# Earlier preparation of the first Strassen-Winograd FFN pair: new order for the second token tile's chunks, gate sums and weight sums moved forward, x1 stored sooner

A Trainium2 kernel in raw Bass, reviewed for correctness before it was run.

## The reference

~~~python
import jax, jax.numpy as jnp
from jax import lax
import numpy as np
D_MODEL = 2048
BATCH = 1
SEQ = 256
DEPTH = 1
MLA_HEADS = 16
MLA_QK_DIM = 128
MLA_V_DIM = 128
MLA_Q_RANK = 512
MLA_KV_RANK = 256
IDX_HEADS = 16
IDX_DIM = 64
IDX_TOPK_MAX = 256
Q_BLOCK = 128
GLA_HEADS = 4
GLA_KEY_DIM = D_MODEL // 2
GLA_VAL_DIM = D_MODEL
GLA_GATE_RANK = 16
GLA_GATE_TAU = 16.0
GLA_CHUNK = 64
FFN_HIDDEN = -(-8 * D_MODEL // (3 * 256)) * 256
N_MIXERS = 2
DEEPNORM_ALPHA = (2 * DEPTH) ** 0.25
DEEPNORM_BETA = (8 * DEPTH) ** -0.25
NORM_EPS = 1e-5
kernel_name = "hybrid_dsa_gla_deepnorm"
def _rms_norm(x, g):
    xf = x.astype(jnp.float32)
    y = xf * lax.rsqrt(jnp.mean(xf * xf, axis=-1, keepdims=True) + NORM_EPS)
    return (y * g.astype(jnp.float32)).astype(x.dtype)
def _layer_norm(x, g, b):
    xf = x.astype(jnp.float32)
    mu = jnp.mean(xf, axis=-1, keepdims=True)
    var = jnp.mean(jnp.square(xf - mu), axis=-1, keepdims=True)
    y = (xf - mu) * lax.rsqrt(var + NORM_EPS)
    return (y * g.astype(jnp.float32) + b.astype(jnp.float32)).astype(x.dtype)
def _swiglu(x, w_gate, w_up, w_down):
    return (jax.nn.silu(x @ w_gate) * (x @ w_up)) @ w_down
def _dsa_mixer(x, w_in, q_norm, kv_norm, w_uq, w_qidx, w_uk, w_uv, w_out):
    B, S, _ = x.shape
    topk = min(IDX_TOPK_MAX, S // 4)
    n_blocks = S // Q_BLOCK
    proj = x @ w_in
    c_q, c_kv, k_idx, w_idx = jnp.split(
        proj, [MLA_Q_RANK, MLA_Q_RANK + MLA_KV_RANK, MLA_Q_RANK + MLA_KV_RANK + IDX_DIM], axis=-1)
    c_q = _rms_norm(c_q, q_norm)
    c_kv = _rms_norm(c_kv, kv_norm)
    key_pos = jnp.arange(S)
    w_scale = IDX_HEADS ** -0.5
    d_scale = IDX_DIM ** -0.5
    attn_scale = MLA_QK_DIM ** -0.5
    def block(i):
        start = i * Q_BLOCK
        q_pos = start + jnp.arange(Q_BLOCK)
        cq = lax.dynamic_slice_in_dim(c_q, start, Q_BLOCK, axis=1)
        wq = lax.dynamic_slice_in_dim(w_idx, start, Q_BLOCK, axis=1)
        q_i = (cq @ w_qidx).reshape(B, Q_BLOCK, IDX_HEADS, IDX_DIM)
        logits = jnp.einsum('bqhd,bsd->bqhs', q_i, k_idx).astype(jnp.float32) * d_scale
        score = jnp.einsum('bqh,bqhs->bqs', wq.astype(jnp.float32) * w_scale, jax.nn.relu(logits))
        causal = key_pos[None, :] <= q_pos[:, None]
        score = jnp.where(causal[None], score, -jnp.inf)
        _, sel = lax.top_k(score, topk)
        valid = sel <= q_pos[None, :, None]
        kv_sel = jax.vmap(lambda c, ix: c[ix])(c_kv, sel)
        q = (cq @ w_uq).reshape(B, Q_BLOCK, MLA_HEADS, MLA_QK_DIM)
        q_lat = jnp.einsum('bqhd,hdr->bqhr', q, w_uk)
        s = jnp.einsum('bqhr,bqkr->bqhk', q_lat, kv_sel).astype(jnp.float32) * attn_scale
        s = jnp.where(valid[:, :, None, :], s, -jnp.inf)
        p = jax.nn.softmax(s, axis=-1).astype(x.dtype)
        o_lat = jnp.einsum('bqhk,bqkr->bqhr', p, kv_sel)
        return jnp.einsum('bqhr,hrv->bqhv', o_lat, w_uv)
    o = lax.map(block, jnp.arange(n_blocks))
    o = o.transpose(1, 0, 2, 3, 4).reshape(B, S, MLA_HEADS * MLA_V_DIM)
    return o @ w_out
def _gla_mixer(x, w_in, w_gk_up, b_gk, head_norm, w_out):
    B, S, _ = x.shape
    H = GLA_HEADS
    dk = GLA_KEY_DIM // H
    dv = GLA_VAL_DIM // H
    C = GLA_CHUNK
    n = S // C
    proj = x @ w_in
    q, k, v, r, g_lr = jnp.split(
        proj, [GLA_KEY_DIM, 2 * GLA_KEY_DIM, 2 * GLA_KEY_DIM + GLA_VAL_DIM,
               2 * GLA_KEY_DIM + 2 * GLA_VAL_DIM], axis=-1)
    log_a = jax.nn.log_sigmoid((g_lr @ w_gk_up + b_gk).astype(jnp.float32)) / GLA_GATE_TAU
    def to_chunks(t, d):
        return t.astype(jnp.float32).reshape(B, n, C, H, d).transpose(1, 0, 3, 2, 4)
    qc = to_chunks(q, dk) * (dk ** -0.5)
    kc = to_chunks(k, dk)
    vc = to_chunks(v, dv)
    gc = to_chunks(log_a, dk)
    tri = jnp.tril(jnp.ones((C, C), dtype=bool))
    def step(state, inp):
        qi, ki, vi, gi = inp
        b = jnp.cumsum(gi, axis=2)
        b_last = b[:, :, -1:, :]
        q_e = qi * jnp.exp(b)
        k_e = ki * jnp.exp(-b)
        intra = jnp.where(tri, jnp.einsum('bhik,bhjk->bhij', q_e, k_e), 0.0)
        o = jnp.einsum('bhik,bhkv->bhiv', q_e, state) + jnp.einsum('bhij,bhjv->bhiv', intra, vi)
        k_dec = ki * jnp.exp(b_last - b)
        state = jnp.exp(b_last[:, :, 0, :])[..., None] * state + jnp.einsum('bhjk,bhjv->bhkv', k_dec, vi)
        return state, o
    state0 = jnp.zeros((B, H, dk, dv), jnp.float32)
    _, o = lax.scan(step, state0, (qc, kc, vc, gc))
    o = o.transpose(1, 0, 3, 2, 4).reshape(B, S, H, dv)
    o = _rms_norm(o, head_norm).reshape(B, S, GLA_VAL_DIM).astype(x.dtype)
    return (o * jax.nn.silu(r)) @ w_out
def setup_inputs(seed: int = 0) -> dict:
    key = jax.random.key(seed)
    ks = iter(jax.random.split(key, 64))
    def nrm(shape, scale):
        return jax.random.normal(next(ks), shape, jnp.float32) * scale
    def gain(n):
        return 1.0 + nrm((n,), 0.02)
    D, F = D_MODEL, FFN_HIDDEN
    beta = DEEPNORM_BETA
    inp = {"x": nrm((BATCH, SEQ, D), 1.0)}
    inp["l0_w_in"] = nrm((D, MLA_Q_RANK + MLA_KV_RANK + IDX_DIM + IDX_HEADS), D ** -0.5)
    inp["l0_q_norm"] = gain(MLA_Q_RANK)
    inp["l0_kv_norm"] = gain(MLA_KV_RANK)
    inp["l0_w_uq"] = nrm((MLA_Q_RANK, MLA_HEADS * MLA_QK_DIM), MLA_Q_RANK ** -0.5)
    inp["l0_w_qidx"] = nrm((MLA_Q_RANK, IDX_HEADS * IDX_DIM), MLA_Q_RANK ** -0.5)
    inp["l0_w_uk"] = nrm((MLA_HEADS, MLA_QK_DIM, MLA_KV_RANK), MLA_KV_RANK ** -0.5)
    inp["l0_w_uv"] = nrm((MLA_HEADS, MLA_KV_RANK, MLA_V_DIM), MLA_KV_RANK ** -0.5)
    inp["l0_w_out"] = nrm((MLA_HEADS * MLA_V_DIM, D), beta * (MLA_HEADS * MLA_V_DIM) ** -0.5)
    inp["l0_ln1_g"] = gain(D)
    inp["l0_ln1_b"] = nrm((D,), 0.02)
    inp["l0_ffn_gate"] = nrm((D, F), D ** -0.5)
    inp["l0_ffn_up"] = nrm((D, F), D ** -0.5)
    inp["l0_ffn_down"] = nrm((F, D), beta * F ** -0.5)
    inp["l0_ln2_g"] = gain(D)
    inp["l0_ln2_b"] = nrm((D,), 0.02)
    inp["l1_w_in"] = nrm((D, 2 * GLA_KEY_DIM + 2 * GLA_VAL_DIM + GLA_GATE_RANK), D ** -0.5)
    inp["l1_w_gk_up"] = nrm((GLA_GATE_RANK, GLA_KEY_DIM), GLA_GATE_RANK ** -0.5)
    inp["l1_b_gk"] = nrm((GLA_KEY_DIM,), 0.1)
    inp["l1_head_norm"] = gain(GLA_VAL_DIM // GLA_HEADS)
    inp["l1_w_out"] = nrm((GLA_VAL_DIM, D), beta * GLA_VAL_DIM ** -0.5)
    inp["l1_ln1_g"] = gain(D)
    inp["l1_ln1_b"] = nrm((D,), 0.02)
    inp["l1_ffn_gate"] = nrm((D, F), D ** -0.5)
    inp["l1_ffn_up"] = nrm((D, F), D ** -0.5)
    inp["l1_ffn_down"] = nrm((F, D), beta * F ** -0.5)
    inp["l1_ln2_g"] = gain(D)
    inp["l1_ln2_b"] = nrm((D,), 0.02)
    return inp
def reference(x,
              l0_w_in, l0_q_norm, l0_kv_norm, l0_w_uq, l0_w_qidx, l0_w_uk, l0_w_uv, l0_w_out,
              l0_ln1_g, l0_ln1_b, l0_ffn_gate, l0_ffn_up, l0_ffn_down, l0_ln2_g, l0_ln2_b,
              l1_w_in, l1_w_gk_up, l1_b_gk, l1_head_norm, l1_w_out,
              l1_ln1_g, l1_ln1_b, l1_ffn_gate, l1_ffn_up, l1_ffn_down, l1_ln2_g, l1_ln2_b):
    layers = (
        ((l0_w_in, l0_q_norm, l0_kv_norm, l0_w_uq, l0_w_qidx, l0_w_uk, l0_w_uv, l0_w_out),
         (l0_ln1_g, l0_ln1_b, l0_ffn_gate, l0_ffn_up, l0_ffn_down, l0_ln2_g, l0_ln2_b)),
        ((l1_w_in, l1_w_gk_up, l1_b_gk, l1_head_norm, l1_w_out),
         (l1_ln1_g, l1_ln1_b, l1_ffn_gate, l1_ffn_up, l1_ffn_down, l1_ln2_g, l1_ln2_b)),
    )
    for i in range(DEPTH):
        mix_p, (ln1_g, ln1_b, w_gate, w_up, w_down, ln2_g, ln2_b) = layers[i]
        if i % N_MIXERS == 0:
            m = _dsa_mixer(x, *mix_p)
        else:
            m = _gla_mixer(x, *mix_p)
        x = _layer_norm(DEEPNORM_ALPHA * x + m, ln1_g, ln1_b)
        x = _layer_norm(DEEPNORM_ALPHA * x + _swiglu(x, w_gate, w_up, w_down), ln2_g, ln2_b)
    return x
_drawn_inputs = setup_inputs
def setup_inputs(seed=0):
    import zlib
    import numpy as np
    out = dict(_drawn_inputs(seed))
    spreads = {}
    factors = {'l0_q_norm': 5.219,
     'l0_kv_norm': 8.0,
     'l0_ln1_g': 2.674,
     'l0_ln1_b': 2.734,
     'l0_ln2_g': 2.791,
     'l0_ln2_b': 2.75}
    for name, (base, spread) in spreads.items():
        noise = np.random.default_rng([zlib.crc32(name.encode()), seed]).standard_normal(out[name].shape)
        drawn = base * np.exp(spread * noise) if base else spread * noise
        out[name] = __import__('jax').numpy.asarray(drawn.astype(out[name].dtype))
    for name, factor in factors.items():
        out[name] = (out[name] * factor).astype(out[name].dtype)
    return out
~~~

## The kernel before

This version passed the check below.

Parts that the change does not touch are left out, as marked.

~~~python
from contextlib import ExitStack
import numpy as np
import concourse.bass as bass
from concourse import mybir
F32 = mybir.dt.float32
F32R = mybir.dt.float32r
ACT = mybir.ActivationFunctionType
ALU = mybir.AluOpType
AX = mybir.AxisListType
P = 128
D = 2048
S = 256
TOK = S // P
KD = D // P
Q_RANK = 512
KV_RANK = 256
IDX_DIM = 64
IDX_HEADS = 16
HEADS = 16
HD = 128
TOPK = min(256, S // 4)
FFN = 5632
KF = FFN // P
ALPHA = 2.0 ** 0.25
EPS = 1e-5
ATTN_SCALE = HD ** -0.5
IDX_SCALE = (IDX_HEADS ** -0.5) * (IDX_DIM ** -0.5)
W_IN = Q_RANK + KV_RANK + IDX_DIM + IDX_HEADS
KQ = Q_RANK // P
KV = KV_RANK // P
GH = 4
GROUPS = HEADS // GH
KEYS = S + P
MASKED = 1e30
NOT_CAUSAL = -3.0e38
TAKEN = -3.4e38
NOT_TAKEN = -3.2e38
RAW_ELEMS = 2048
HALF = RAW_ELEMS // 2
RING = 4
IN_COLS = S + W_IN
IN_SLOTS = 7
IN_RING = 3
IN_HELD = 6
IN_CUT = S + Q_RANK
IN_EARLY = 2
HIGH_FIRST = 4
IN_SPLITS = KD + HIGH_FIRST
WARM = 4
TURN_AT = 2
TURN_OUT = (4, 5, 6, 7)
R_QIDX = IN_SPLITS // 2
R_GROUP = 12
R_OUT = R_GROUP + 2 * GROUPS
R_FFN = R_OUT + KD
R_DOWN = R_FFN + 2 * KF
POOL_NORM = HEADS - GH
EARLY = 6
TILE_AFTER = (6, 10)
PIECE_OF = {s: s + EARLY for s in range(4 * GROUPS - EARLY)}
MORE = range(2 * R_GROUP + 4, 2 * R_GROUP + 8)
SPLIT_OF = {s: 2 * R_GROUP + 10 + s for s in range(10)}
SPLIT_OF.update({13: 2 * R_OUT + 4, 15: 2 * R_OUT + 5, 17: 2 * R_OUT + 6, 18: 2 * R_OUT + 7})
RELU = 3
CHUNKS = D // 512
LAST_PARTS = ((0, 0, 512), (1, 0, 512), (2, 0, 256), (2, 256, 512))
GC = 512
COL_GROUPS = D // GC
OUT_K = HALF // GC
OUT_HALVES = KD // OUT_K
M_PIECE = (1, 1, 2, 2)
M_PER_GROUP = sum(M_PIECE)
M_GROUP = 4
M_OUT = M_GROUP + GROUPS * M_PER_GROUP
M_DOWN = M_OUT + COL_GROUPS
def first_bank(s):
    g, j = divmod(s, 4)
    return M_GROUP + M_PER_GROUP * g + sum(M_PIECE[:j])
FC = 2 * P
TILES = FFN // FC
TILE_HALVES = KD // 2
GU_EARLY = 5
T1_CHUNKS = (2, 3, 0, 1)
T1_HALVES = (4, 5, 6, 7, 0, 1, 2, 3)
USED_FFN = KD - 1 + (OUT_HALVES - 1) * COL_GROUPS
USED_DOWN = USED_FFN + 3 + (TILE_HALVES - 1) * (TILES - 1)
PAIRS = TILES // 2
BLOCKS = 3
PAIR_K = 2 * BLOCKS
PLAIN = (KD - PAIR_K) // 2
PLAIN_SLOTS = 4
P1, P5, P6, P7, P2, P3, P4 = range(7)
def ffn_sequence():
    steps = []
    for p in range(1, PAIRS):
        for product, end in zip((P1, P5, P6, P7), range(1, PLAIN)):
            steps += [(p, "two", product), (p, "third", product), (p - 1, "second", end)]
        steps += [(p, part, product) for product in (P2, P3) for part in ("two", "third")]
        steps += [(p, "first", 0), (p, "two", P4), (p, "third", P4)]
# ... lines 100 to 102 left out
FFN_STEPS = ffn_sequence()
HID_AT = 1
LAST_HID_AT = 4
BLOCK_MOVES = 4 * 16
V_FFN = 2 * R_FFN
HALVES_1 = TILE_HALVES - PLAIN + 1
V_PAIRS = V_FFN + TILE_HALVES + HALVES_1
V_DOWN = V_PAIRS + len(FFN_STEPS)
V_OF = {step: V_PAIRS + n for n, step in enumerate(FFN_STEPS)}
FFN_ENDS = tuple(sorted([V_OF[p, "second", PLAIN - 1] for p in range(PAIRS)]
                        + [V_OF[p, "first", PLAIN - 1] for p in range(1, PAIRS)]))
USED_PAIRS = USED_FFN + 3 + HALVES_1
Q_FACTOR = ("a11", "s1", "s2", "s3", "a12", "s4", "a22")
DOWN_QUADS = (0, 2, 4, 6, 8, 10, 12)
DOWN_PAIRS = 2
# ... lines 118 to 120 left out
Q_BLOCK = (B11, B21, B11, B22, B12, B11, B21)
Q_SUM = {2: T1, 4: T3, 5: T2, 6: T4}
PRODUCTS = 7
FOLDS = 8
REST = ((18, 19), (20, 21)), ((14, 15), (16, 17), (18, 19), (20, 21))
# ... lines 126 to 151 left out
DOWN_SLOTS, DOWN_UNITS = down_plan()
RING_BLOCKS = 2 * RING
LAST_LATE = RING
LAST_TURN = 5
LAST_HID = 13
# ... lines 157 to 168 left out
PLACES, BEFORE = ring_places()
FREED = {v: min(w for w in BEFORE if BEFORE[w] >= v) for v in range(V_PAIRS, V_DOWN)}
SLOT_FIRST = tuple(min(u for u, unit in enumerate(DOWN_UNITS) if unit[1] == b) for b in range(len(DOWN_SLOTS)))
SLOT_LAST = tuple(max(u for u, unit in enumerate(DOWN_UNITS) if unit[1] == b) for b in range(len(DOWN_SLOTS)))
LAST_OF = tuple(max(u for u, unit in enumerate(DOWN_UNITS) if unit[0] == pair and unit[4][0] == "plain"
                    and unit[4][2] == col) for pair in range(DOWN_PAIRS) for col in range(2))
FIRST_REST = tuple(min(u for u, unit in enumerate(DOWN_UNITS) if unit[0] == pair
                       and DOWN_SLOTS[unit[1]][1] == f"n{col + 1}") for pair in range(DOWN_PAIRS) for col in range(2))
LAST_PRODUCT = tuple(max(u for u, unit in enumerate(DOWN_UNITS) if unit[0] == pair and unit[4][0] == "product")
                     for pair in range(DOWN_PAIRS))
PAIR_FIRST = (0, FIRST_REST[1] + 2 * len(REST[0]))
FIRST_N2 = tuple(min(u for u, unit in enumerate(DOWN_UNITS) if unit[0] == 1 and unit[4][0] == kind and unit[4][2] == n)
                 for kind, n in (("product", 3), ("plain", 1)))
AFTER_IN = {R_QIDX: IN_SPLITS - 3, R_QIDX + 1: IN_SPLITS - 2, R_QIDX + 2: IN_SPLITS, R_QIDX + 3: IN_SPLITS}
# ... lines 183 to 188 left out
def layer_kernel(nc, a):
    ctx = ExitStack()
    with ctx:
        def sb(name, shape, dt=F32):
            return ctx.enter_context(nc.sbuf_tensor(name, shape, dt))
        def sem(name):
            return ctx.enter_context(nc.semaphore(name))
# ... lines 196 to 256 left out
        PROJ = Q_RANK + KV_RANK + 2 * IDX_DIM + IDX_HEADS
# ... lines 258 to 290 left out
        acc = ctx.enter_context(nc.psum_tensor("acc", [P, 4, 512], F32))
        tp = ctx.enter_context(nc.psum_tensor("tp", [P, 4, 512], F32))
# ... lines 293 to 361 left out
        blocks_out = nc.dram_tensor("hid_blocks", (P, 4, 8 * 32), F32, kind="Internal").ap()
# ... lines 363 to 425 left out
        def two(p, block):
            return (quad_1[:, 0:2, :] if p == 1 else raw[:, 2:4, :])[:, :, block * GC:(block + 1) * GC]
        def third(p, block):
            return (quad_1[:, 2, :] if p == 1 else third_raw[:])[:, block * GC:(block + 1) * GC]
        def part_full(kind):
# ... lines 431 to 470 left out
        def _(sp):
# ... lines 472 to 487 left out
            for g in range(GROUPS):
# ... lines 489 to 491 left out
                if g == 0:
                    sp.dma_start(xn[:], a["x"].rearrange("(t p) d -> p t d", p=P)).then_inc(xn_full, 16)
            with sp.Fori(0, COL_GROUPS) as g:
                for j in range(RING):
# ... lines 496 to 502 left out
            def load_part(p, kind, part):
                if p == 1:
                    sp.wait_ge(acc_full, M_OUT + COL_GROUPS)
                elif p == 2:
                    sp.wait_ge(lo_done, V_OF[0, "second", PLAIN - 1] + 1)
                elif part == B11:
                    sp.wait_ge(t4_done, 2 * (p - 2) + (1 if kind == "two" else 2))
# ... lines 510 to 515 left out
                else:
                    sp.dma_start(third(p, part), src[:, 2, :]).then_inc(third_full[part], 16)
            def load_plain(p, n):
                m = 2 * PLAIN * (p - 1) + n
                if m < PLAIN_SLOTS:
                    sp.wait_ge(lo_done, V_FFN + TILE_HALVES + m + 1)
                else:
                    before = divmod(m - PLAIN_SLOTS, 2 * PLAIN)
                    tile, h = divmod(before[1], PLAIN)
                    sp.wait_ge(lo_done, V_OF[before[0] + 1, ("first", "second")[tile], h] + 1)
                e0 = BLOCKS * RAW_ELEMS + n * HALF
                sp.dma_start(plain_raw(m), w_pairs[p - 1][:, e0:e0 + HALF]).then_inc(plain_full[m % PLAIN_SLOTS], 16)
            def load_down(b):
                if b < 2:
                    sp.wait_ge(lo_done, V_OF[PAIRS - 1, "two", P4] + 1)
                elif b < RING:
                    sp.wait_ge(lo_done, V_OF[PAIRS - 1, "second", PLAIN - 3 + 2 * (b - 2)] + 1)
                else:
                    sp.wait_ge(down_lo_done, SLOT_LAST[b - RING] + 1)
# ... lines 535 to 539 left out
                sp.dma_start(blocks_out, local[:].rearrange("p b c i t s -> p b (c i t s)")).then_inc(blocks_stored, 16)
            def blocks_load(p):
                sp.wait_ge(blocks_stored, 16 * (p + 1))
                if p > 0:
                    sp.wait_ge(ffn_lo, p)
                    sp.wait_ge(s_step, 4 * min(p, len(DOWN_QUADS)))
                src = blocks_out.rearrange("(n p) b e -> b p n e", n=4)
                for b in range(4):
                    dst = turned[32 * b:32 * b + 32, :, :, :, :, :].rearrange("p n c i t s -> p n (c i t s)")
                    sp.dma_start(dst, src[b]).then_inc(ffn_turned, 16)
            x1_rows = a["out"].rearrange("(t p) d -> p t d", p=P)
            load_tile(0)
            for part in (B11, B12, B22, B21):
                load_part(1, "two", part)
            load_tile(1)
            for part in (B11, B12, B22, B21):
                load_part(1, "third", part)
            sp.wait_ge(x1_done, TOK * CHUNKS)
            sp.dma_start(x1_rows, xn[:]).then_inc(x1_stored, 16)
            for n in range(PLAIN_SLOTS):
                load_plain(1, n)
            for p in range(1, PAIRS):
                for n in range(PLAIN_SLOTS if p == 1 else 0, 2 * PLAIN):
                    if p < PAIRS - 1 and n == 3 or (p, n) == (1, PLAIN_SLOTS):
                        load_part(p + 1, "two", B12)
                        load_part(p + 1, "third", B12)
                    if p < PAIRS - 1 and n == 4:
                        for part in (B11, B22):
                            load_part(p + 1, "two", part)
                            load_part(p + 1, "third", part)
                    load_plain(p, n)
                    if p > 1 and n == 1:
                        blocks_load(p - 2)
                    if n in (PLAIN, PLAIN + 1) and p == PAIRS - 1:
# ... lines 574 to 582 left out
            sp.wait_ge(ffn_full, TILES)
            sp.wait_ge(x1_stored, 16)
            sp.dma_start(x1[:], x1_rows).then_inc(x1_back, 16)
            for b in range(RING, RING + 2):
                load_down(b)
# ... lines 588 to 601 left out
            for n, (c, c0, c1) in enumerate(LAST_PARTS):
                store(CHUNKS + 2 + n, 1, c, c0, c1)
            sp.wait_ge(out_done, 16 * (CHUNKS + 1 + len(LAST_PARTS)))
        @block.scalar
        def _(act):
# ... lines 607 to 632 left out
            def take(m, dst):
                act.wait_ge(acc_full, m + 1)
                src = acc[:, m % 4, :]
                if len(dst.shape) == 3:
# ... lines 637 to 772 left out
            def turned_hi(t, n):
                c = T1_CHUNKS[n] if t == 1 else n
                act.wait_ge(xt_full, CHUNKS * t + n + 1)
                src = tp[:, c, :].rearrange("p (k s) -> p k s", s=P)
                act.activation(act_t[:, 4 * c:4 * c + 4, 0, t * P:(t + 1) * P], src, ACT.Copy).then_inc(xt_hi, 1)
# ... lines 778 to 794 left out
                if i == 1:
                    act.wait_ge(g_lo, 1)
                if i > 1:
                    act.wait_ge(local_done, i // 2)
                act.activation(hid[:, i % 2, :, :], banks_of(i)[:, :, 0:FC], ACT.Silu).then_inc(ffn_sig, 1)
            def hid_hi(p):
                act.wait_ge(ffn_turned, BLOCK_MOVES * (p + 1))
                if p < len(DOWN_QUADS):
                    act.wait_ge(s_step, 4 * p + 2)
                act.activation(hid_blocks(p, 0), turned_blocks, ACT.Copy).then_inc(ffn_hi, 1)
            def hi_1(h):
                used = used_ffn(0, h + RING) if h < RING else used_ffn(1, h - RING)
                hi_loop(used, fills(R_FFN + h // 2) + 1, h % 2, h // 2)
            def gate_sums_hi():
                act.wait_ge(x1_stored, 16)
                act.wait_ge(g_step, 5)
                act.activation(s_gate[:, 0, :, :, :], g_sum[:, :, 0:2, :], ACT.Copy)
                act.activation(s_third[:, 0, :, :], g_sum[:, :, 2, :], ACT.Copy).then_inc(g_hi, 1)
            SOURCE = {P1: B11, P5: B11, P6: B11, P7: B12, P2: B21, P3: B22, P4: B21}
            def sum_wait(p, kind, n):
                q = 2 * (p - 1) + (kind == "third")
                if n == P1:
                    act.wait_ge(part_full(kind)[B11], 16 * p)
                elif n == P5:
                    act.wait_ge(t1_done, q + 1)
                elif n == P6:
                    act.wait_ge(t2_done, q + 1)
                elif n == P7:
                    act.wait_ge(t3_done, q + 1)
                elif n == P2:
                    act.wait_ge(part_full(kind)[B21], 16 * p)
# ... lines 826 to 829 left out
            def hi_step(p, kind, n):
                v = V_OF[p, kind, n]
                if kind in ("two", "third"):
# ... lines 833 to 837 left out
                    else:
                        act.activation(ring_hi[:, ring(v, 1)], third(p, SOURCE[n]), ACT.Copy).then_inc(hi_done, 1)
                elif p == 0:
                    h = HALVES_1 + n - 1
# ... lines 842 to 851 left out
            def before_hi(v):
                for p in range(1, PAIRS):
                    first, second = banks_of(2 * p), banks_of(2 * p + 1)
                    for n, dst, sign in ((P1, first[:, 0, :], 1.0), (P6, second[:, 0, :], -1.0),
                                         (P7, first[:, 1, :], 1.0)):
                        if v == FREED[V_OF[p, "third", n]]:
                            if n == P1:
                                act.wait_ge(ffn_hid, 2 * p - 1)
                            act.wait_ge(*used_step(V_OF[p, "third", n]))
                            act.activation(dst, second[:, 1, :], ACT.Copy, scale=sign).then_inc(seeded, 1)
                    if v == V_OF[p, "two", P4]:
                        act.wait_ge(*used_step(V_OF[p, "third", P5]))
                        if p > 1:
                            act.wait_ge(blocks_stored, 16 * (p - 1))
                        act.activation(y_s[:], tp[:, 2, :], ACT.Copy).then_inc(y_taken, 1)
                for i, end in enumerate(FFN_ENDS):
                    if v == FREED[end]:
                        silu_step(1 + i)
            for h in range(HALVES_1):
                hi_1(h)
                if h == 3:
                    silu_step(0)
            for p, kind, n in FFN_STEPS:
                before_hi(V_OF[p, kind, n])
                hi_step(p, kind, n)
                if (p, kind, n) == (0, "second", 1):
                    gate_sums_hi()
                if (kind, n) == ("first", HID_AT) and p > 1:
                    hid_hi(p - 2)
                if (p, kind, n) == (PAIRS - 1, "second", LAST_HID_AT):
                    hid_hi(PAIRS - 2)
                if (kind, n) == ("first", HID_AT) and 2 <= p < len(DOWN_QUADS) + 2:
                    q = p - 2
                    act.wait_ge(s_step, 4 * q + 4)
                    act.activation(s_t[:, q, 0, :, :], s_sum[:, q, 1, :, :], ACT.Copy).then_inc(s_hi, 1)
            def down_hi_unit(u):
                _, b, block, width, what = DOWN_UNITS[u]
                if u == SLOT_FIRST[b]:
                    act.wait_ge(raw_full[down_slot(b)], 16 * down_fill(b))
                if what[0] == "product" and what[2] in Q_SUM:
                    act.wait_ge(t_done, 4 * (len(DOWN_QUADS) * DOWN_UNITS[u][0] + what[1]) + Q_SUM[what[2]] + 1)
                before = BEFORE.get(V_DOWN + u, V_DOWN + FIRST_REST[2] - 1)
# ... lines 894 to 915 left out
        def _(dve):
# ... lines 917 to 949 left out
            def rms_chain(n, width):
                cols = slice(TOK * n, TOK * n + TOK)
                mean, root, inv = rstd4[:, cols], rms_v[:, cols], rms_r[:, cols]
                dve.wait_ge(ssq_done, TOK * n + TOK)
                dve.tensor_scalar(mean, ssq[:, cols], 1.0 / width, EPS, ALU.mult, ALU.add).then_inc(rms_var, 1)
                dve.wait_ge(rms_sqrt, n + 1)
                dve.reciprocal(inv, root).then_inc(rms_inv, 1)
# ... lines 957 to 1017 left out
            for s in range(HEADS + 4):
# ... lines 1019 to 1022 left out
                if s < HEADS:
                    dve.wait_ge(qk_full, s + 1)
                    dve.scalar_tensor_tensor(out=neg_s[:, s % 2, :], in0=tp[:, s % 2, 0:KEYS],
                                             scalar=-ATTN_SCALE, in1=key_bias[:], op0=ALU.mult,
                                             op1=ALU.add).then_inc(neg_done, 1)
                    if s >= 1:
                        dve.wait_ge(exp_done, 2 * s)
# ... lines 1030 to 1085 left out
            dve.scalar_tensor_tensor(out=acc[:, 3, :], in0=xn[:, 1, 3 * GC:4 * GC], scalar=ALPHA, in1=acc[:, 3, :],
                                     op0=ALU.mult, op1=ALU.add).then_inc(res_done, 1)
            for j in range(GU_EARLY):
                lo_to(gu_lo[:, j, :], gu_hi[:, j, :], 2 * R_FFN + j, j // 2, j % 2)
            def row_var(t, n):
                dve.wait_ge(stat_done, TOK * COL_GROUPS * ((n + 1) // 2) - 1 + t)
                dve.bn_aggr(mean_var[:, 2 * t:2 * t + 2], stats[:, t, :]).then_inc(aggr_done, 1)
            def row_rstd(t, n):
# ... lines 1094 to 1105 left out
            def shift(x, t, c, rows_, scaled, done, n=None):
                part = x[:, t, c * 512:(c + 1) * 512]
                dve.wait_ge(scaled, CHUNKS * t + (c if n is None else n) + 1)
                dve.scalar_tensor_tensor(out=part, in0=part, scalar=ln_r[:, t:t + 1],
                                         in1=rows_[:, 1, c * 512:(c + 1) * 512], op0=ALU.mult,
                                         op1=ALU.add).then_inc(done, 1)
            def normalize(x, t, rows_, scaled, done):
                for c in range(CHUNKS):
# ... lines 1114 to 1117 left out
            def turned_lo(t, n):
                c = T1_CHUNKS[n] if t == 1 else n
                dve.wait_ge(xt_hi, CHUNKS * t + n + 1)
                dve.tensor_tensor(act_t[:, 4 * c:4 * c + 4, 1, t * P:(t + 1) * P],
                                  tp[:, c, :].rearrange("p (k s) -> p k s", s=P),
                                  act_t[:, 4 * c:4 * c + 4, 0, t * P:(t + 1) * P], ALU.subtract).then_inc(xt_lo, 1)
            def late_lo(h):
                lo_loop(2 * R_FFN + h, h % 2, h // 2)
            def last_residual(x, scale, n_acc, n_res):
                part = x[:, 0, 3 * GC:4 * GC]
                dve.wait_ge(acc_t0_full, n_acc)
                dve.scalar_tensor_tensor(out=part, in0=part, scalar=scale, in1=acc[:, 2, :], op0=ALU.mult,
                                         op1=ALU.add).then_inc(res_done, 1)
                dve.wait_ge(res_done, n_res)
                dve.bn_stats(stats[:, 0, 18:24], part).then_inc(stat_done, 1)
# ... lines 1133 to 1136 left out
            for c in range(CHUNKS):
                turned_lo(0, c)
            dve.wait_ge(acc_full, M_OUT + COL_GROUPS)
            dve.bn_stats(stats[:, 1, 18:24], acc[:, 3, :]).then_inc(stat_done, 1)
            def centre_1(n):
# ... lines 1142 to 1178 left out
            LOW_OF = {P1: B11, P5: B11, P6: B11, P7: B12, P2: B21, P3: B22, P4: B21}
# ... lines 1180 to 1195 left out
            def sum_1(p, kind):
                part = two if kind == "two" else third
                dve.wait_ge(part_full(kind)[B12], 16 * p)
                dve.tensor_tensor(part(p, B11), part(p, B11), part(p, B12), ALU.add).then_inc(t1_done, 1)
            def sum_3(p, kind):
                part = two if kind == "two" else third
                dve.wait_ge(part_full(kind)[B22], 16 * p)
                dve.tensor_tensor(part(p, B12), part(p, B12), part(p, B22), ALU.add).then_inc(t3_done, 1)
            def sum_2(p, kind):
                part = two if kind == "two" else third
                dve.tensor_tensor(part(p, B11), part(p, B11), part(p, B22), ALU.add).then_inc(t2_done, 1)
            def sum_4(p, kind):
                part = two if kind == "two" else third
                dve.wait_ge(t2_done, 2 * (p - 1) + (1 if kind == "two" else 2))
                dve.tensor_tensor(part(p, B21), part(p, B11), part(p, B21), ALU.add).then_inc(t4_done, 1)
            def before_lo(v):
                for i, end in enumerate(FFN_ENDS):
                    if v == FREED[end]:
                        gate_up(1 + i)
            def add_y(p):
                second = banks_of(2 * p + 1)
                dve.wait_ge(y_taken, p)
                dve.wait_ge(*used_step(V_OF[p, "third", P3]))
                dve.tensor_tensor(second[:, 0, :], y_s[:], second[:, 0, :], ALU.add).then_inc(y_added, 1)
                dve.wait_ge(seeded, 3 * p)
                dve.tensor_tensor(second[:, 1, :], y_s[:], second[:, 1, :], ALU.subtract).then_inc(y_added, 1)
            for h in range(HALVES_1):
                lo_loop(V_FFN + TILE_HALVES + h, h % 2, h // 2)
                if h == 3:
                    gate_up(0)
            for p, kind, n in FFN_STEPS:
                before_lo(V_OF[p, kind, n])
                lo_step(p, kind, n)
                if (kind, n) == ("third", P1):
                    sum_1(p, "two")
                    sum_1(p, "third")
                if (kind, n) == ("second", 1) and p < PAIRS - 1:
                    sum_3(p + 1, "two")
                    sum_3(p + 1, "third")
                if n == P5 and kind in ("two", "third"):
                    sum_2(p, kind)
                if n == P2 and kind in ("two", "third"):
                    sum_4(p, kind)
                if (kind, n) == ("first", HID_AT):
                    add_y(p)
                    if p > 1:
                        hid_lo(p - 2)
                    turn_hid(p - 1)
                if (p, kind, n) == (PAIRS - 1, "second", LAST_HID_AT):
                    hid_lo(PAIRS - 2)
            def down_lo_unit(u):
                _, b, block, width, _ = DOWN_UNITS[u]
# ... lines 1248 to 1250 left out
            def t_sum(u):
# ... lines 1252 to 1255 left out
                if n == 3:
                    dve.wait_ge(t_done, 4 * (len(DOWN_QUADS) * pair + q) + 3)
                dve.tensor_tensor(block_of(b, dst), block_of(b, x), block_of(b, y), ALU.add).then_inc(t_done, 1)
            product_1, y, product_6, product_7 = (tp[:, n, :] for n in range(4))
            u2, u3 = (hid[:, n, :, :].rearrange("p t f -> p (t f)") for n in range(2))
# ... lines 1261 to 1308 left out
            dve.scalar_tensor_tensor(out=acc[:, 3, :], in0=x1[:, 1, 3 * GC:4 * GC], scalar=1.0, in1=acc[:, 3, :],
                                     op0=ALU.mult, op1=ALU.add).then_inc(res_done, 1)
            dve.wait_ge(ln2_rows_full, 32)
            def gain_into(c):
# ... lines 1313 to 1319 left out
            gain_into(2)
            dve.wait_ge(acc_full, M_DOWN + COL_GROUPS)
            dve.bn_stats(stats[:, 1, 18:24], acc[:, 3, :]).then_inc(stat_done, 1)
            row_var(1, 4)
# ... lines 1324 to 1328 left out
            row_rstd(1, 4)
            dve.wait_ge(y_scaled, CHUNKS + 1)
            dve.scalar_tensor_tensor(out=part, in0=part, scalar=ln_r[:, 1:2], in1=ln2_rows[:, 1, 3 * GC:4 * GC],
                                     op0=ALU.mult, op1=ALU.add).then_inc(y_done, 1)
            for c, c0, c1 in LAST_PARTS:
                dve.wait_ge(shift_full, c + 1)
                dve.scalar_tensor_tensor(out=x1[:, 1, c * 512 + c0:c * 512 + c1], in0=acc[:, c, c0:c1],
                                         scalar=ln_r[:, 1:2], in1=ln2_rows[:, 1, c * 512 + c0:c * 512 + c1],
                                         op0=ALU.mult, op1=ALU.add).then_inc(y_done, 1)
        @block.gpsimd
        def _(pool):
# ... lines 1340 to 1357 left out
                               pattern=[[-1, P]], channel_multiplier=1).then_inc(mask_done, 1)
            def lo_pool(v):
                pool.wait_ge(hi_done, v + 1)
                pool.wait_ge(lo_done, v)
                w = v % RING
                pool.tensor_tensor(more_lo[:, w, :], raw[:, v // 2 % RING, v % 2 * HALF:(v % 2 + 1) * HALF],
                                   more_hi[:, w, :], ALU.subtract).then_inc(lo_done, 1)
            pool.wait_ge(score_step, 2 * IDX_HEADS)
            for v in MORE:
                lo_pool(v)
            for s in range(POOL_NORM):
                pool.wait_ge(inv_done, s + 1)
                for t, cols, n in blocks:
                    pool.tensor_scalar(prob[:, s % 3, cols], prob[:, s % 3, cols],
                                       row_inv[:, (s + 1) % 2, t:t + 1], None, ALU.mult).then_inc(prob_done, 1)
            pool.wait_ge(xt_lo, TOK * CHUNKS)
            first_k = act_t[:, 0:PAIR_K, :, :].rearrange("p (q k) x s -> p q k x s", q=BLOCKS)
            pool.tensor_tensor(x1_t[:], first_k[:, :, :, 0, :], first_k[:, :, :, 1, :], ALU.add).then_inc(g_step, 1)
            a11, a12 = x1_t[:, :, 0, 0:P], x1_t[:, :, 1, 0:P]
            a21, a22 = x1_t[:, :, 0, P:S], x1_t[:, :, 1, P:S]
            g_s1, g_s2, g_s3, g_s4 = (g_sum[:, n, :, :] for n in range(4))
            pool.wait_ge(g_step, 1)
            pool.tensor_tensor(g_s1, a21, a22, ALU.subtract).then_inc(g_step, 1)
            pool.tensor_tensor(g_s3, a11, a21, ALU.subtract).then_inc(g_step, 1)
            pool.wait_ge(g_step, 3)
            pool.tensor_tensor(g_s2, g_s1, a11, ALU.subtract).then_inc(g_step, 1)
            pool.wait_ge(g_step, 4)
            pool.tensor_tensor(g_s4, a12, g_s2, ALU.add).then_inc(g_step, 1)
            a11, a12, a21, a22 = (turned[:, :, 0, c, t, :] for t in range(TOK) for c in range(2))
            def factor_sums(q):
                s2, s3, s4 = (s_sum[:, q, 1, n, :].rearrange("p (n s) -> p n s", n=4) for n in (S2, S3, S4))
                pool.wait_ge(ffn_turned, BLOCK_MOVES * (q + 1))
                pool.tensor_tensor(s3, a11, a21, ALU.subtract).then_inc(s_step, 1)
                pool.wait_ge(s_step, 4 * q + 1)
                pool.tensor_tensor(a21, a21, a22, ALU.subtract).then_inc(s_step, 1)
                pool.wait_ge(s_step, 4 * q + 2)
                pool.tensor_tensor(s2, a21, a11, ALU.subtract).then_inc(s_step, 1)
                pool.wait_ge(s_step, 4 * q + 3)
                pool.tensor_tensor(s4, a12, s2, ALU.add).then_inc(s_step, 1)
            def factor_low(q):
                pool.wait_ge(s_hi, q + 1)
                pool.tensor_tensor(s_t[:, q, 1, :, :], s_sum[:, q, 1, :, :], s_t[:, q, 0, :, :],
# ... lines 1400 to 1404 left out
            for p in range(1, PAIRS):
                if 0 <= p - 2 < len(DOWN_QUADS):
                    factor_low(p - 2)
                if p - 1 < len(DOWN_QUADS):
                    factor_sums(p - 1)
            pool.wait_ge(xt_full, TOK * CHUNKS)
            pool.affine_select(out=ident[:], in_=ident[:], compare_op=ALU.not_equal, fill=-1.0, base=0,
                               pattern=[[-1, P]], channel_multiplier=1).then_inc(ident_done, 1)
        @block.tensor
        def _(pe):
# ... lines 1415 to 1483 left out
            def tile_of(v, n, kts, act_tiles, m, half):
# ... lines 1485 to 1499 left out
                if half == 1:
                    last.then_inc(acc_full, 1)
            for half in range(4):
                v = 2 * R_QIDX + half
# ... lines 1504 to 1510 left out
            def piece(s, tiles=range(4)):
# ... lines 1512 to 1523 left out
                for t in range(TOK):
                    pe.wait_ge(taken, m + t - 3)
                    steps = [(k, x, wp) for k in range(KV) for x, wp in ((0, hi_), (0, lo_), (1, hi_))]
                    for n, (k, x, wp) in enumerate(steps):
                        last = pe.matmul(acc[:, (m + t) % 4, :], ckv_t[:, k, x, t * P:(t + 1) * P],
                                         wp[:, v % RING, k * 512:(k + 1) * 512], start=(n == 0),
                                         stop=(n == len(steps) - 1))
                    last.then_inc(acc_full, 1)
            pe.wait_ge(c_hi, KQ + KV + 1)
            pe.wait_ge(c_lo, KQ + KV)
# ... lines 1534 to 1554 left out
            def wide(bank0, lhs, w, k_n, stop):
                def of(t, k, n):
                    return product(bank0, t, lhs, k, (w_hi, w_lo), w, n, k == 0, stop and (k, n) == k_n[-1])
                if stop:
# ... lines 1559 to 1561 left out
                    for k, n in k_n:
                        last = of(1, k, n)
                    last.then_inc(acc_full, 1)
                    return None
                for k, n in k_n:
# ... lines 1567 to 1569 left out
            def out_k(ks, g):
                h = ks[0] // OUT_K
                if ks[0] == 0 and g <= 1:
                    pe.wait_ge(taken, M_OUT - 2 + 2 * g)
                elif ks[0] == 0:
                    pe.wait_ge(res_done, TOK * (g - 1))
# ... lines 1576 to 1623 left out
            def turn_in(t, n):
                c = T1_CHUNKS[n] if t == 1 else n
                pe.wait_ge(x1_done, CHUNKS * t + n + 1)
                if t == 1:
                    pe.wait_ge(xt_lo, c + 1)
                for b in range(4):
                    k = 4 * c + b
                    last = pe.transpose(tp[:, c, b * P:(b + 1) * P], xn[:, t, k * P:(k + 1) * P], ident[:])
                last.then_inc(xt_full, 1)
            def last_out_group():
# ... lines 1634 to 1652 left out
                for h in range(1, OUT_HALVES):
                    last = half_of(1, h)
                    last.then_inc(*((pe_used, 1) if h < OUT_HALVES - 1 else (acc_full, 1)))
                    if h in TURN_OUT:
                        turn_in(0, TURN_OUT.index(h))
# ... lines 1658 to 1670 left out
            def first_tile():
                pe.wait_ge(res_done, TOK * (COL_GROUPS - 1))
                for h in range(TILE_HALVES):
                    pe.wait_ge(xt_lo, h // 2 + 1)
                    if h < GU_EARLY:
                        pe.wait_ge(lo_done, 2 * R_FFN + h + 1)
                        gu_half(0, 0, h, first=0)
                    else:
                        pe.wait_ge(hi_done, 2 * R_FFN + h + 1)
                        gu_half(0, 0, h, ((0, 0), (1, 0)), first=0)
                    if h == 4:
                        turn_in(1, 0)
                turn_in(1, 1)
                for h in range(GU_EARLY, TILE_HALVES):
                    pe.wait_ge(lo_done, 2 * R_FFN + h + 1)
                    gu_half(0, 0, h, ((0, 1),), first=0, last=TILE_HALVES - 1)
                for n, h in enumerate(T1_HALVES):
                    if n % 2 == 0:
                        pe.wait_ge(xt_lo, CHUNKS + n // 2 + 1)
                    last = gu_half(1, 1, h, first=T1_HALVES[0], last=T1_HALVES[-1])
                    if n < 3:
                        last.then_inc(pe_used, 1)
                    if n in (1, 3):
                        turn_in(1, 2 + n // 2)
                last.then_inc(ffn_full, 1)
            def half_1(h, cols):
                for n in range(2):
                    for t in range(TOK):
                        for x, part in ((0, ring_hi), (0, ring_lo), (1, ring_hi)):
                            last = pe.matmul(banks_of(1)[:, t, :], act_t[:, 2 * h + n, x, t * P:(t + 1) * P],
                                             part[:, cols][:, n * GC:(n + 1) * GC],
                                             start=((h, n, x) == (0, 0, 0) and part is ring_hi),
                                             stop=((h, n, x) == (TILE_HALVES - 1, 1, 1)))
                last.then_inc(*((pe_used, 1) if h < TILE_HALVES - 1 else (ffn_full, 1)))
            def factor(q, what, x):
                if what[0] == "s":
# ... lines 1707 to 1710 left out
            def pair_product(p, kind, n):
# ... lines 1712 to 1716 left out
                if kind == "two":
# ... lines 1718 to 1723 left out
                    if n in (P2, P7, P4):
                        pe.wait_ge(seeded, 3 * p - 2 + (P2, P7, P4).index(n))
                pe.wait_ge(lo_done, v + 1)
                quads = (0, 1) if kind == "two" else (2,)
# ... lines 1728 to 1752 left out
            for h in range(HALVES_1):
                pe.wait_ge(lo_done, V_FFN + TILE_HALVES + h + 1)
                half_1(h, slice(h % RING * HALF, (h % RING + 1) * HALF))
            for p, kind, n in FFN_STEPS:
# ... lines 1757 to 1789 left out
            def down_waits(u):
# ... lines 1791 to 1799 left out
                if u == PAIR_FIRST[1]:
                    pe.wait_ge(fold_done, FOLDS)
                    pe.wait_ge(res_done, TOK * (COL_GROUPS + 1))
                if u == FIRST_N2[0]:
                    pe.wait_ge(res_done, TOK * (COL_GROUPS + 2) - 1)
                if u == FIRST_N2[1]:
                    pe.wait_ge(res_done, TOK * (COL_GROUPS + 2))
                pe.wait_ge(down_lo_done, u + 1)
            for u in range(FIRST_REST[3]):
                down_waits(u)
                if u in LAST_OF:
                    for t in range(TOK):
                        plain_unit(u, (t,)).then_inc(*((acc_t0_full, 1) if t == 0 else (acc_full, 1)))
                elif DOWN_UNITS[u][4][0] == "product":
                    product_unit(u).then_inc(down_used, 1)
                else:
                    plain_unit(u, range(TOK)).then_inc(down_used, 1)
            for t in range(TOK):
                if t == 1:
                    pe.wait_ge(res_done, 2 * TOK * COL_GROUPS - 1)
                for u in range(FIRST_REST[3], len(DOWN_UNITS)):
                    if t == 0:
                        pe.wait_ge(down_lo_done, u + 1)
                    last = plain_unit(u, (t,))
                last.then_inc(*((acc_t0_full, 1) if t == 0 else (acc_full, 1)))
            pe.wait_ge(ln2_rows_full, 32)
            pe.wait_ge(diag_done, 1)
# ... lines 1827 to 1829 left out
_OUT = ((1, S, D), "float32")
def kernel(**inputs):
# ... lines 1832 to 1866 left out
    for name, value in arrays.items():
        value = np.ascontiguousarray(value)
        feed["in_" + name] = value
        aps[name] = nc.dram_tensor("in_" + name, value.shape, mybir.dt.from_np(value.dtype),
                                   kind="ExternalInput").ap()
    aps["out"] = nc.dram_tensor("out_0", (S, D), F32, kind="ExternalOutput").ap()
# ... lines 1873 to 1876 left out
~~~

## The change

The change brings forward the work that the first FFN pair needs, so that the tensor engine meets fewer waits when the pair products begin. The second token tile's chunks are turned in the order 2, 0, 1, 3, which lets Pool form the activation sums of the first six k tiles per token tile and before chunk 3 is ready. The x1 store moves ahead of the "third" weight loads, so the scalar engine can round the gate sums right after the first Silu. Pair 1's B12 + B22 weight sums move into the vector engine's loop over tile 1's halves.

~~~diff
--- before.py
+++ after.py
@@ -79,10 +79,10 @@
 FC = 2 * P
 TILES = FFN // FC
 TILE_HALVES = KD // 2
 GU_EARLY = 5
-T1_CHUNKS = (2, 3, 0, 1)
-T1_HALVES = (4, 5, 6, 7, 0, 1, 2, 3)
+T1_CHUNKS = (2, 0, 1, 3)
+T1_HALVES = (4, 5, 0, 1, 2, 3, 6, 7)
 USED_FFN = KD - 1 + (OUT_HALVES - 1) * COL_GROUPS
 USED_DOWN = USED_FFN + 3 + (TILE_HALVES - 1) * (TILES - 1)
 PAIRS = TILES // 2
 BLOCKS = 3
@@ -551,12 +551,12 @@
             load_tile(0)
             for part in (B11, B12, B22, B21):
                 load_part(1, "two", part)
             load_tile(1)
+            sp.wait_ge(x1_done, TOK * CHUNKS)
+            sp.dma_start(x1_rows, xn[:]).then_inc(x1_stored, 16)
             for part in (B11, B12, B22, B21):
                 load_part(1, "third", part)
-            sp.wait_ge(x1_done, TOK * CHUNKS)
-            sp.dma_start(x1_rows, xn[:]).then_inc(x1_stored, 16)
             for n in range(PLAIN_SLOTS):
                 load_plain(1, n)
             for p in range(1, PAIRS):
                 for n in range(PLAIN_SLOTS if p == 1 else 0, 2 * PLAIN):
@@ -806,9 +806,9 @@
                 used = used_ffn(0, h + RING) if h < RING else used_ffn(1, h - RING)
                 hi_loop(used, fills(R_FFN + h // 2) + 1, h % 2, h // 2)
             def gate_sums_hi():
                 act.wait_ge(x1_stored, 16)
-                act.wait_ge(g_step, 5)
+                act.wait_ge(g_step, 6)
                 act.activation(s_gate[:, 0, :, :, :], g_sum[:, :, 0:2, :], ACT.Copy)
                 act.activation(s_third[:, 0, :, :], g_sum[:, :, 2, :], ACT.Copy).then_inc(g_hi, 1)
             SOURCE = {P1: B11, P5: B11, P6: B11, P7: B12, P2: B21, P3: B22, P4: B21}
             def sum_wait(p, kind, n):
@@ -870,13 +870,12 @@
             for h in range(HALVES_1):
                 hi_1(h)
                 if h == 3:
                     silu_step(0)
+                    gate_sums_hi()
             for p, kind, n in FFN_STEPS:
                 before_hi(V_OF[p, kind, n])
                 hi_step(p, kind, n)
-                if (p, kind, n) == (0, "second", 1):
-                    gate_sums_hi()
                 if (kind, n) == ("first", HID_AT) and p > 1:
                     hid_hi(p - 2)
                 if (p, kind, n) == (PAIRS - 1, "second", LAST_HID_AT):
                     hid_hi(PAIRS - 2)
@@ -1220,17 +1219,20 @@
                 dve.wait_ge(seeded, 3 * p)
                 dve.tensor_tensor(second[:, 1, :], y_s[:], second[:, 1, :], ALU.subtract).then_inc(y_added, 1)
             for h in range(HALVES_1):
                 lo_loop(V_FFN + TILE_HALVES + h, h % 2, h // 2)
+                if h == 1:
+                    sum_3(1, "two")
                 if h == 3:
+                    sum_3(1, "third")
                     gate_up(0)
             for p, kind, n in FFN_STEPS:
                 before_lo(V_OF[p, kind, n])
                 lo_step(p, kind, n)
                 if (kind, n) == ("third", P1):
                     sum_1(p, "two")
                     sum_1(p, "third")
-                if (kind, n) == ("second", 1) and p < PAIRS - 1:
+                if (kind, n) == ("second", 1) and 0 < p < PAIRS - 1:
                     sum_3(p + 1, "two")
                     sum_3(p + 1, "third")
                 if n == P5 and kind in ("two", "third"):
                     sum_2(p, kind)
@@ -1369,20 +1371,24 @@
                 pool.wait_ge(inv_done, s + 1)
                 for t, cols, n in blocks:
                     pool.tensor_scalar(prob[:, s % 3, cols], prob[:, s % 3, cols],
                                        row_inv[:, (s + 1) % 2, t:t + 1], None, ALU.mult).then_inc(prob_done, 1)
-            pool.wait_ge(xt_lo, TOK * CHUNKS)
             first_k = act_t[:, 0:PAIR_K, :, :].rearrange("p (q k) x s -> p q k x s", q=BLOCKS)
-            pool.tensor_tensor(x1_t[:], first_k[:, :, :, 0, :], first_k[:, :, :, 1, :], ALU.add).then_inc(g_step, 1)
+            pool.wait_ge(acc_full, M_OUT + COL_GROUPS)
+            for t in range(TOK):
+                pool.wait_ge(xt_lo, CHUNKS * t + (T1_CHUNKS.index(1) if t == 1 else 1) + 1)
+                cols = slice(t * P, (t + 1) * P)
+                pool.tensor_tensor(x1_t[:, :, :, cols], first_k[:, :, :, 0, cols], first_k[:, :, :, 1, cols], ALU.add)\
+                    .then_inc(g_step, 1)
             a11, a12 = x1_t[:, :, 0, 0:P], x1_t[:, :, 1, 0:P]
             a21, a22 = x1_t[:, :, 0, P:S], x1_t[:, :, 1, P:S]
             g_s1, g_s2, g_s3, g_s4 = (g_sum[:, n, :, :] for n in range(4))
-            pool.wait_ge(g_step, 1)
+            pool.wait_ge(g_step, 2)
             pool.tensor_tensor(g_s1, a21, a22, ALU.subtract).then_inc(g_step, 1)
             pool.tensor_tensor(g_s3, a11, a21, ALU.subtract).then_inc(g_step, 1)
-            pool.wait_ge(g_step, 3)
+            pool.wait_ge(g_step, 4)
             pool.tensor_tensor(g_s2, g_s1, a11, ALU.subtract).then_inc(g_step, 1)
-            pool.wait_ge(g_step, 4)
+            pool.wait_ge(g_step, 5)
             pool.tensor_tensor(g_s4, a12, g_s2, ALU.add).then_inc(g_step, 1)
             a11, a12, a21, a22 = (turned[:, :, 0, c, t, :] for t in range(TOK) for c in range(2))
             def factor_sums(q):
                 s2, s3, s4 = (s_sum[:, q, 1, n, :].rearrange("p (n s) -> p n s", n=4) for n in (S2, S3, S4))
@@ -1687,9 +1693,9 @@
                 for n, h in enumerate(T1_HALVES):
                     if n % 2 == 0:
                         pe.wait_ge(xt_lo, CHUNKS + n // 2 + 1)
                     last = gu_half(1, 1, h, first=T1_HALVES[0], last=T1_HALVES[-1])
-                    if n < 3:
+                    if GU_EARLY - 1 <= h < TILE_HALVES - 1:
                         last.then_inc(pe_used, 1)
                     if n in (1, 3):
                         turn_in(1, 2 + n // 2)
                 last.then_inc(ffn_full, 1)
~~~

## The check

The check is the build for the chip, then a run in the instruction-level simulator with its race detector on. The run must end, and the outputs must be finite and agree with the reference within bounds. The ways it can end:

A. it passes
B. a data race: two accesses to the same memory (SBUF, PSUM or DRAM) that nothing orders, a PSUM bank conflict among them
C. a semaphore race: a wait that different increments can meet, or an increment or clear that is not ordered with a wait and can change what the wait sees
D. deadlock or hang: instructions wait on each other for ever, whether the build finds the cycle, the simulator stops, or the run times out
E. NaN or inf turns up in an output or on the way
F. wrong values: finite, but they differ from the reference by more than the check allows
G. a read of memory that was never written or still holds another tile's data, or an access out of bounds
H. the build refuses the kernel: no space, an operand or instruction that the hardware rules do not allow, or a check of the builder such as low-precision accumulation
I. the chip stops the program with an error

## The review, before the run

**Chunk order (safe).** Chunk c holds halves 2c and 2c+1, so `T1_CHUNKS = (2, 0, 1, 3)` gives `T1_HALVES = (4, 5, 0, 1, 2, 3, 6, 7)`. `turn_in`, `turned_hi` and `turned_lo` all map n to c through the table. The PE wait `CHUNKS + n // 2 + 1` matches that order. The hidden `centre_1` is assumed to use the same table.

**pe_used (safe).** The old `n < 3` meant halves 4, 5, 6. The new test `GU_EARLY - 1 <= h < TILE_HALVES - 1` picks the same halves in the same order. There are still three increments, so `USED_FFN + 3` holds. Half 6 is now released at n = 6, after all transposes. The scalar engine's `turned_hi` calls evidently precede the `hi_1` loop, so no cycle appears.

**Pool (counts safe).** k tiles 0 to 5 lie in chunks 0 and 1.
- Token tile 0 waits for `xt_lo` 2.
- Token tile 1 waits for 4 + 2 + 1 = 7, which covers n = 0, 1, 2, that is chunks 2, 0, 1.
- `g_step` now runs 2, 4, 5, 6, and every visible wait is raised by one.
- The `acc_full` wait covers last-out-group reads by PE. What `x1_t` shares memory with is not visible, so some doubt remains.

**x1 store and gate sums (safe).** SP waits `x1_done` 8, which depends on none of the "third" loads. `gate_sums_hi` runs after `silu_step(0)`, when all transposes out of `xn` are done, and still waits `x1_stored`. No deadlock was found.

**Weight sums of pair 1 (least trust).** The sums work in place:
- `sum_1`: B11 = B11 + B12, after waiting `part_full(kind)[B12]`.
- `sum_3`: B12 = B12 + B22, after waiting only `part_full(kind)[B22]`.

Before the change, `sum_1(1, …)` ran at `(1, "third", P1)` and `sum_3(1, …)` one step later, at `(0, "second", 1)`. The vector engine had therefore already waited for B12's load when `sum_3` touched it, and `sum_1` had already read the unmodified B12. Pairs 2 and up keep that order.

Now `sum_3(1, "two")` runs at h == 1 and `sum_3(1, "third")` at h == 3, both ahead of `sum_1(1, …)`. Two things break.

1. **Ordering.** Nothing visible on the vector engine's path has waited for B12's DMA. `lo_loop` for tile 1 concerns the raw ring, and the scalar engine's `hi_1` does not wait on any part either. B12 and B22 are separate DMAs with separate semaphores. The Trainium skill's page "DMA: Bandwidth & Descriptors" says completion is not FIFO per issuing engine, so B22's 16 says nothing about B12 on a DMA engine that B22's load does not use. The kernel agrees elsewhere: SP waits `x1_stored` before reloading x1 on its own queue. `sum_3` thus reads and overwrites quad_1's B12 block with no order against the DMA that writes it, unless B22's load runs on all the DMA engines of B12's.

2. **Values.** Even with B12 landed, `sum_1` then computes B11 + (B12 + B22), which is T2 where T1 belongs. `sum_2` adds B22 again and `sum_4` carries the error on. P5, P6 and P4 of pair 1 are wrong over six of the sixteen k tiles, for 512 of 5632 hidden columns. That error is of the products' own size, far beyond rounding.

Both faults are certain from the visible lines. The detector should meet the unordered access during the run, before the outputs are compared. If the detector took one queue's DMAs as ordered, the wrong sums would be what shows.

The repair is to keep `sum_1(1, kind)` ahead of `sum_3(1, kind)`. Moving `sum_1` forward too would overwrite B11, so the P1 steps would have to finish reading it first. Writing T3 to another place, with a wait on B12, would also serve.

Chances: A 2%, B 66%, C 2%, D 3%, E 1%, F 23%, G 2%, H 1%, I 0%.

Forecast: B

## The result

The version failed with a data race.

~~~text
RaceCondition: Single-core race (core 0)
READ(quad_1_93) without proper synchronization with prior op WRITE(quad_1_93) which is DVE instruction #302, but this READ is only synchronized with DVE instructions through #301.
Prior Instruction I-3292 : DVE TensorTensor wait:S[two_full3]>=16 out=[dt.float32@quad_1_93_set+1024:[[6144, 128], [2048, 2], [1, 512]]] in=[dt.float32@quad_1_93_set+1024:[[6144, 128], [2048, 2], [1, 512]], dt.float32@quad_1_93_set+1536:[[6144, 128], [2048, 2], [1, 512]]] op=AluOpType.add  update:S[t3_done]++1
Current Instruction I-3306 : DVE TensorTensor wait:S[two_full2]>=16 out=[dt.float32@quad_1_93_set:[[6144, 128], [2048, 2], [1, 512]]] in=[dt.float32@quad_1_93_set:[[6144, 128], [2048, 2], [1, 512]], dt.float32@quad_1_93_set+1024:[[6144, 128], [2048, 2], [1, 512]]] op=AluOpType.add  update:S[t1_done]++1
~~~

## The repair

A later version passed the same check. Against the failing version:

~~~diff
--- before.py
+++ after.py
@@ -1214,30 +1214,27 @@
             def add_y(p):
                 second = banks_of(2 * p + 1)
                 dve.wait_ge(y_taken, p)
                 dve.wait_ge(*used_step(V_OF[p, "third", P3]))
                 dve.tensor_tensor(second[:, 0, :], y_s[:], second[:, 0, :], ALU.add).then_inc(y_added, 1)
                 dve.wait_ge(seeded, 3 * p)
                 dve.tensor_tensor(second[:, 1, :], y_s[:], second[:, 1, :], ALU.subtract).then_inc(y_added, 1)
             for h in range(HALVES_1):
                 lo_loop(V_FFN + TILE_HALVES + h, h % 2, h // 2)
-                if h == 1:
-                    sum_3(1, "two")
                 if h == 3:
-                    sum_3(1, "third")
                     gate_up(0)
             for p, kind, n in FFN_STEPS:
                 before_lo(V_OF[p, kind, n])
                 lo_step(p, kind, n)
                 if (kind, n) == ("third", P1):
                     sum_1(p, "two")
                     sum_1(p, "third")
-                if (kind, n) == ("second", 1) and 0 < p < PAIRS - 1:
+                if (kind, n) == ("second", 1) and p < PAIRS - 1:
                     sum_3(p + 1, "two")
                     sum_3(p + 1, "third")
                 if n == P5 and kind in ("two", "third"):
                     sum_2(p, kind)
                 if n == P2 and kind in ("two", "third"):
                     sum_4(p, kind)
                 if (kind, n) == ("first", HID_AT):
                     add_y(p)
                     if p > 1:
~~~

## Which parts matter

Each of these was run through the same check:

- only the part of the repair at lines 1223 to 1226 (from `if h == 1:`) of the failing version: failed with a data race, as before
- only the part of the repair at lines 1234 to 1234 (from `if (kind, n) == ("second", 1) and 0 < p < PAIRS - 1:`) of the failing version: failed with a data race, as before

## Why

**The fault.** The weight sums work in place, so their order matters. `sum_1` writes B11 = B11 + B12 and `sum_3` writes B12 = B12 + B22.

Before the change, `sum_1(1, …)` ran at `(1, "third", P1)`. `sum_3(1, …)` ran at the next step, `(0, "second", 1)`, so `sum_1` read the loaded B12. The change calls `sum_3(1, "two")` at `h == 1` and `sum_3(1, "third")` at `h == 3`, both ahead of `sum_1(1, …)`.

**The message.** A block is `GC` = 512 elements wide.
- I-3292 writes `quad_1_93` at offset 1024, reads 1024 and 1536, waits on `two_full3` and increments `t3_done`. This is `sum_3(1, "two")`, with B12 at 1024 and B22 at 1536. Its `[2048, 2]` step matches `quad_1[:, 0:2, :]`.
- I-3306 writes offset 0, reads 0 and 1024, waits on `two_full2` and increments `t1_done`. This is `sum_1(1, "two")`, which reads the B12 that `sum_3` has just rewritten.

`sum_1` waits only for `part_full(kind)[B12]`, the load. By the message, nothing that DVE had waited for by then covers that `t3_done` increment. The visible waiter is the scalar engine's P7 step, which comes later. So DVE is known to be done only through #301, while the write is #302. The same-engine read after write has no semaphore wait that orders it, and the detector stops there.

**The arithmetic behind it.** A wait on `t3_done` in `sum_1` should silence this report (not run) but would leave wrong sums. `sum_1` would give B11 + B12 + B22, which is T2 where T1 belongs. `sum_2` would add B22 once more, and `sum_4` would build on that. P5, P6 and P4 of pair 1 would be wrong over `PAIR_K` = 6 of 16 k tiles. The check stopped before any output was compared, so this is read from the code.

**The repair.** It removes both early `sum_3` calls and drops `0 <` from the condition, so `sum_3(1, …)` again follows `sum_1(1, …)`. That cures the order of the sums as well as the report. The rest of the change stays and passes: chunk order, x1 store, earlier gate sums, the `pe_used` test and the split Pool sums.

Both parts of it are needed, as the runs of parts show.
- With only the condition restored, the early `sum_3` calls remain and `sum_1` still reads their output unguarded.
- With only the early calls removed, `sum_3(1, …)` never runs, and that version still failed with a data race. Its message is not printed. A likely place is `sum_2(1, …)`, which reads B22 with no wait of its own and relied on `sum_3` having waited for `part_full(kind)[B22]`.

**Not settled.** `sum_3` at `h == 1` also reads B12 with no visible wait on B12's own load, yet the detector let I-3292 pass. SP issues B12 before B22, so the detector may take one queue's loads as ordered, or lines left out may order them.

## On a chip

The wrong sums follow from the code's order wherever `sum_1` sees the B12 that `sum_3` wrote, which is the likely case on a chip. A stale read, which would return the B12 from before `sum_3`, is less likely: the Trainium skill's page "VectorE: DVE Perf Modes" reports stale data between consecutive unsynchronised Vector instructions, and that one intervening instruction removes it, and `sum_3(1, "third")` at least stands between these two.

## The review in hindsight

The letter was right, and so was the root: `sum_3` moved ahead of `sum_1` over a block that both use in place. The step that decided it was setting the old order of the two sums beside the new one.

The access named as the race was another one. The review expected the report at "`sum_3` thus reads and overwrites quad_1's B12 block with no order against the DMA that writes it", but the detector passed that instruction and stopped at `sum_1`'s read.

The fallback also failed: "If the detector took one queue's DMAs as ordered, the wrong sums would be what shows". It treated `sum_1`'s read of the rewritten B12 as a fault of values alone and did not ask what orders it after `sum_3`. The visible code points to the answer: `sum_1` waits only for `part_full(kind)[B12]`, while `sum_4` does wait for `t2_done` before it reads what `sum_2` wrote. "Both faults are certain" was too strong for the DMA race.

## What to carry to other kernels

When an in-place step is moved earlier, list every later reader of the block it overwrites and check which version each one needs. Then check that each reader of the new version is ordered after the writer by a semaphore wait, directly or through another engine, or by an explicit drain, even when both run on the vector engine, and that each reader of the old version comes before the write and, at least on another engine, has finished by then. Check also which waits the moved step performed for its neighbours. A wait that merely silences the detector does not restore the right operands.
